# A change to a kernel

A Trainium2 kernel in raw Bass. Each change is traced through the code before it is run; then its result is given, and at the end why.

## The inputs

From the reference program:

~~~python
D_MODEL = 1024
BATCH = 1
SEQ = 256
DEPTH = 1
CHUNK = 64
Q_BLOCK = 128
N_MEM = 256
MIX_WIDTH = D_MODEL
FOX_WIDTH = MIX_WIDTH // 2
HGRN_WIDTH = MIX_WIDTH - FOX_WIDTH
FOX_HEAD_DIM = 64
FOX_HEADS = FOX_WIDTH // FOX_HEAD_DIM
HGRN_KEY_DIM = 128
HGRN_HEADS = HGRN_WIDTH // HGRN_KEY_DIM
HGRN_VAL_DIM = HGRN_WIDTH // HGRN_HEADS
X_HEADS = 4
X_HEAD_DIM = D_MODEL // X_HEADS
D_FF = 4 * D_MODEL
EPS = 1e-6
SPLITS = (FOX_WIDTH, FOX_WIDTH, FOX_WIDTH, FOX_HEADS, HGRN_WIDTH, HGRN_WIDTH, HGRN_WIDTH, HGRN_WIDTH)
IN_COLS = sum(SPLITS)
MEM_TOKENS = 256
N_MEM_HEADS = 4
DH_MEM = 128
MEM_WIDTH = N_MEM_HEADS * DH_MEM
N_DIFF_HEADS = 8
DH_DIFF = 64
DIFF_Q_WIDTH = N_DIFF_HEADS * 2 * DH_DIFF
DIFF_V_WIDTH = N_DIFF_HEADS * 2 * DH_DIFF
POOL_WINDOWS = (2, 4, 8, 16)
POOL_GROUPS = len(POOL_WINDOWS)
POOL_GROUP_WIDTH = 128
POOL_WIDTH = POOL_GROUPS * POOL_GROUP_WIDTH
N_BRANCHES = 3
D_FF_2 = 2816
CONV_WIDTH = 3
NORM_EPS = 1e-6
_drawn_inputs = setup_inputs
def setup_inputs(seed=0):
    out = dict(first_inputs(seed))
    for name, value in second_inputs(seed + 1).items():
        if name != "x":
            out[name + "_2"] = value
    return out
def setup_inputs(seed=0):
    import zlib
    import numpy as np
    out = dict(_drawn_inputs(seed))
    spreads = {}
    factors = {'norm_mix_g': 2.892,
     'hgrn_lb_logits': 8.0,
     'hgrn_norm_g': 5.323,
     'norm_x_g': 8.0,
     'norm_mem_g': 8.0,
     'lambda_q1_2': 64.0,
     'lambda_k1_2': 3.225,
     'lambda_q2_2': 22.04,
     'norm_mem_2': 8.0,
     'conv_b_2': 3.411,
     'norm_ff_g': 8.0,
     'lambda_k2_2': 8.0,
     'subln_g_2': 8.0,
     'pool_scale_2': 8.0}
    for name, (base, spread) in spreads.items():
        noise = np.random.default_rng([zlib.crc32(name.encode()), seed]).standard_normal(out[name].shape)
        drawn = base * np.exp(spread * noise) if base else spread * noise
        out[name] = __import__('jax').numpy.asarray(drawn.astype(out[name].dtype))
    for name, factor in factors.items():
        out[name] = (out[name] * factor).astype(out[name].dtype)
    return out
~~~

## The kernel

This version passes the check below. Parts that the changes do not touch are left out, as marked.

~~~python
from contextlib import ExitStack
import concourse.bass as bass
from concourse import mybir
F32 = mybir.dt.float32
F32R = mybir.dt.float32r
U32 = mybir.dt.uint32
BF16 = mybir.dt.bfloat16
ALU = mybir.AluOpType
ACT = mybir.ActivationFunctionType
AX = mybir.AxisListType.X
P = 128
D = 1024
KT = D // P
T = 256
TT = T // P
# ... lines 16 to 20 left out
NT2 = FF2 // P
RING = 3
SLAB = 2048
NEG = -1e30
EPS = 1e-6
# ... lines 26 to 30 left out
def plan(w):
    slabs, first = [], {}
    def cols(name, wt, c0, n, nk=8, c=256, evac="act", k0=0):
        first[name] = len(slabs)
# ... lines 35 to 38 left out
        first[name] = len(slabs)
# ... lines 40 to 44 left out
        first[name] = len(slabs)
# ... lines 46 to 83 left out
def two_blocks(nc, w, out):
# ... lines 85 to 88 left out
    slabs, first = plan(w)
    NS = len(slabs)
# ... lines 91 to 98 left out
    with ExitStack() as ctx:
        def sem(name):
            return ctx.enter_context(nc.semaphore(name))
# ... lines 102 to 106 left out
        whi = sb("whi", [P, RING, SLAB], F32R)
# ... lines 108 to 111 left out
        xn = sb("xn", [P, TT, D])
        junk = sb("junk", [P, 512], BF16)
        kmT = sb("kmT", [P, 4, T])
        vm = sb("vm", [P, TT, 512])
        ident = sb("ident", [P, P])
        cols = sb("cols", [P, 256])
        negF = sb("negF", [P, T], F32R)
        pick = sb("pick", [P, FOX_H], F32R)
        dg = sb("dg", [P, TT, P])
        ss = sb("ss", [P, 10, 2, 2])
        rs = sb("rs", [P, 10, 2])
        half_neg = sb("half_neg", [P, 16])
# ... lines 124 to 183 left out
        with ExitStack() as r5:
            gpost = sb("gpost", [P, D], at=r5)
            yhi = sb("yhi", [P, KT, T], F32R, at=r5)
            ylo = sb("ylo", [P, KT, T], F32R, at=r5)
            mixf = sb("mixf", [P, 512], at=r5)
            vhi = sb("vhi", [P, NT2, T], F32R, at=r5)
            vlo = sb("vlo", [P, NT2, T], F32R, at=r5)
# ... lines 191 to 193 left out
        tb = ctx.enter_context(nc.psum_tensor("tb", [P, 4, 512], F32))
        acc = ctx.enter_context(nc.psum_tensor("acc", [P, 2, TT, 512], F32))
        names = ["norm_mix_g", "norm_x_g", "norm_mem_g", "norm_ff_g", "norm_mix_pre_2", "norm_mem_2", "norm_ffn_pre_2"]
        C = {n: 8 * i + (8 if i else 0) for i, n in enumerate(names)}
        C["pool_scale_2"], C["lb"], C["hgrn_norm_g"], C["subln_g_2"], C["conv_b_2"] = 64, 8, 68, 69, 70
        C["final_norm_g"], C["conv_w_2"] = 114, 122
        NC0, NCW = 122, 132
        raw_landed = [sem(f"raw_landed{i}") for i in range(RING)]
        hi_ready, lo_ready, slab_done = sem("hi_ready"), sem("lo_ready"), sem("slab_done")
        act_emptied, dve_emptied = sem("act_emptied"), sem("dve_emptied")
        x_in = [sem(f"x_in{q}") for q in range(4)]
        first_rows_in, piece_hi, piece_lo = sem("first_rows_in"), sem("piece_hi"), sem("piece_lo")
        piece_in = {(r, p): sem(f"piece_in{r}_{p}") for r in range(RING) for p in range(3)}
        spread_made, spread_kept, x_scaled = sem("spread_made"), sem("spread_kept"), sem("x_scaled")
        rows_in, lam_in, bias_in, mem_in, mem2_in = (sem(n) for n in "rows_in lam_in bias_in mem_in mem2_in".split())
        pw_in, gfin_in, gpost_in, gpost2_in, stored = (sem(n) for n in "pw_in gfin_in gpost_in gpost2_in stored".split())
        act_link, dve_link, pool_link = sem("act_link"), sem("dve_link"), sem("pool_link")
        warm_ready = sem("warm_ready")
# ... lines 212 to 217 stand in the diff
        hg = sems("hg", "ln sf sq qs d e z prod merged out sq2 ss rs rec rd gsig gg kk")
        fx = sems("fx", "z l F")
        fox = sems("fox", "scores read max exp p pt ptc pv pvhi pvlo")
        cr = sems("cr", "scores max exp p pt ptc pv pvhi pvlo")
        df = sems("df", "scores read max exp p pt ptc pv o")
        me = sems("me", "scores max exp p pt ptc pv pvhi pvlo")
        ffn = sems("ffn", "sq hi lo")
        pl = sems("pl", "ready mm hi lo")
        lamx, oss, ors, gx, gates_ready, h_ready, post_made = (
            sem(n) for n in "lamx oss ors gx gates_ready h_ready post_made".split())
        mix = sems("mix", "f hi lo")
        cvs = sems("cvs", "base tap1 y gelu f hi lo")
        FILL, g0 = {}, 0
        BY_TILE = ("h4",)
# ... lines 232 to 234 left out
        NORM = {n: i for i, n in enumerate(["x", "mem", "mem2", "h1", "h2", "h3", "x2", "mix", "h4", "end"])}
        SRC = {n: 4 * i for i, n in enumerate(["h1", "h2", "x2", "h4", "end"])}
        SS = {n: 4 * i for i, n in enumerate(["x", "mem", "mem2", "h1", "h2", "h3", None, "mix", "h4", "end"])}
        RS = {n: 2 * i for i, n in enumerate(["x", "mem", "mem2", "h1", "h2", "h3", "mix", "h4", "end"])}
        DG = {n: 2 * i for i, n in enumerate(["mem", "mem2", "h4"])}
# ... lines 240 to 245 left out
        QUARTERS = [(t, c) for t in range(TT) for c in range(2)]
# ... lines 247 to 255 left out
        def wait_quarter(engine, n, q):
            if q < 3:
                engine.wait_ge(part_done, PARTS[n] + q + 1)
            else:
                engine.wait_ge(slab_done, n + 1)
        LEVELS = 9
        def slab(t, n, nk):
            return t[:, n % RING, :nk * slabs[n][3]].rearrange("p (k c) -> p k c", k=nk)
# ... lines 264 to 267 left out
        def low_slab(n, nk):
            return low(n).rearrange("p (k c) -> p k c", k=nk)
        def fill_steps(name):
            g0, n = FILL[name]
            if name not in BY_TILE:
                return [(g0 + g + 1, g, slice(0, T)) for g in range(n)]
            return [(g0 + 4 * t + g + 1, g, slice(t * P, t * P + P)) for t in range(TT) for g in range(4)]
        def fill_bank(name, g):
            b = BANKS[name][g % len(BANKS[name])]
            return tb[:, b, :] if b < 4 else acc[:, (b - 4) // 2, b % 2, :]
        def cross_bank(i):
# ... lines 279 to 284 stand in the diff
            w = slabs[n][2] * slabs[n][3] // PIECES[n]
            return slice(p * w, p * w + w)
        def turn_steps(name, q):
            t, c = BY_HALF[q]
            return [(FILL[name][0] + 2 * q + j + 1, 2 * c + j, turn_bank(2 * q + j), slice(t * P, t * P + P)) for j in range(2)]
        def turn_bank(step):
            return tb[:, 2 + step % 4, :] if step % 4 < 2 else acc[:, 0, step % 2, :]
        factor_r = dg[:, :, :].rearrange("p t c -> p (t c)")
        both_r = dg[:, :, :].rearrange("p (a t) c -> p a (t c)", a=1).broadcast_to([P, 2, T])
        def quarter(t, q, order=QUARTERS):
            tt, c = order[q]
            return t[:, tt, c * 512:c * 512 + 512]
# ... lines 297 to 299 left out
        START = {"x": 16, "rec": 32, "h1": 16, "h2": 16, "x2": 16, "a": 16, "h4": 16}
        def home(room, name):
            return room[:, START[name]:START[name] + KT * T].rearrange("p (k t) -> p k t", k=KT)
        XHI = {n: home(xhi_room, n) for n in START}
        XLO = {n: home(xlo_room, n) for n in START}
        block = ctx.enter_context(nc.Block())
        @block.sync
        def _(sp):
            def load(n, src=None, wait=None):
                if n >= RING:
                    sp.wait_ge(lo_ready, n - RING + 1 if wait is None else wait)
# ... lines 311 to 321 left out
            def loop(name, src, iters):
                n0 = first[name]
# ... lines 324 to 326 left out
            def load_x(q):
                t, c = QUARTERS[q]
                sp.dma_start(quarter(h, q), w["x"][t * P:t * P + P, c * 512:c * 512 + 512]).then_inc(x_in[q], 16)
            def load_piece(n, p):
# ... lines 331 to 336 left out
                sp.dma_start(slab(raw, n, nk)[:, k, :], ap[:, k, :]).then_inc(landed_at, 16)
# ... lines 338 to 346 left out
            for n in names[1:]:
                sp.dma_start(fs[C[n]:C[n] + 8, 0, 0:P], w[n].rearrange("a (k p) -> (a k) p", p=P)).then_inc(rows_in, 16)
# ... lines 349 to 360 left out
            for i, n in enumerate(("lambda_q1_2", "lambda_k1_2", "lambda_q2_2", "lambda_k2_2")):
                sp.dma_start(fpt[:, 0, 64 * i:64 * i + 64], w[n].broadcast_to([P, 64])).then_inc(lam_in, 16)
# ... lines 363 to 381 left out
        def _(pool):
# ... lines 383 to 402 left out
            def diagonal(name, t):
                if DG[name] and t == 0:
                    pool.wait_ge(fil["t"], sum(FILL[[m for m in DG if DG[m] == DG[name] - 2][0]]))
                k = NORM[name]
                pool.wait_ge(nrm["rs"], RS[name] + t + 1)
                pool.tensor_scalar(dg[:, t, :], ident[:, :], rs[:, k, t:t + 1], None, ALU.mult).then_inc(nrm["dg"], 1)
            def rms(name):
                k = NORM[name]
                for t in range(TT):
                    pool.wait_ge(nrm["ss"], SS[name] + 2 * t + 2)
                    link(pool.tensor_scalar(rs[:, k, t:t + 1], ss[:, k, t, 0:1], ss[:, k, t, 1:2], EPS, ALU.add, ALU.add))
                    pool.tensor_tensor(rs[:, k, t:t + 1], rs[:, k, t:t + 1], half_neg[:, 0:1], ALU.pow).then_inc(nrm["rs"], 1)
                    if name in DG:
                        diagonal(name, t)
            def scale_cross():
# ... lines 418 to 422 left out
                pool.tensor_scalar(rden[:, 0, 2:4], rs[:, k, :], -1.0, None, ALU.mult).then_inc(nrm["rs"], 2)
            def square_scale():
                k = NORM["h2"]
                pool.wait_ge(nrm["ss"], SS["h2"] + 4)
# ... lines 427 to 429 left out
                pool.tensor_tensor(rs[:, k, :], rs[:, k, :], rs[:, k, :], ALU.mult).then_inc(nrm["rs"], 2)
            def gain_fin():
                pool.wait_ge(gfin_in, 16)
                for q, (t, c) in enumerate(BY_HALF):
                    pool.wait_ge(nrm["src"], SRC["x2"] + q + 1)
                    pool.tensor_tensor(quarter(xn, q, BY_HALF), quarter(h, q, BY_HALF), gbc[:, c * 512:c * 512 + 512], ALU.mult)\
                        .then_inc(gained_fin, 1)
            def rms_twice(name):
                k = NORM[name]
                pool.wait_ge(nrm["ss"], SS[name] + 8)
# ... lines 440 to 448 left out
                pool.tensor_scalar(rden[:, 2, 2:4], both, -(P ** -0.5), None, ALU.mult).then_inc(nrm["rs"], 2)
# ... lines 450 to 456 left out
            pool.sem_inc(consts_ready, 1)
            pool.wait_ge(fil["t"], FILL["x"][0] + 4)
            pool.dma_start(xn[:, :, :], w["mem"].rearrange("(t p) c -> p t c", p=P)).then_inc(mem_in, 16)
# ... lines 460 to 470 left out
            pool.wait_ge(fil["t"], FILL["mem"][0] + 4)
            pool.dma_start(xn[:, :, :], w["mem_2"].rearrange("(t p) c -> p t c", p=P)).then_inc(mem2_in, 16)
# ... lines 473 to 485 left out
            pool.wait_ge(hg["ss"], 1)
            link(pool.tensor_scalar(small[:, 8:16], small[:, 0:8], 1.0 / P, EPS, ALU.mult, ALU.add))
            pool.tensor_tensor(small[:, 8:16], small[:, 8:16], half_neg[:, 0:8], ALU.pow).then_inc(hg["rs"], 1)
# ... lines 489 to 505 left out
            pool.sem_inc(consts_ready, 1)
            pool.wait_ge(dve_emptied, dve_evacs[first["up"] + 1])
            for g, win in enumerate(POOL_W):
# ... lines 509 to 511 left out
                    link(pool.tensor_tensor(dst[:, PAD:], src[:, PAD:], src[:, PAD - width:PAD + T - width], ALU.add))
                    src, width, b = dst, 2 * width, 1 - b
                n = win - 1
                dst = uw[:, b, :]
                pool.tensor_scalar(dst[:, PAD + n:], src[:, PAD + n:], 1.0 / win, 0.0, ALU.mult, ALU.add)
                link(pool.tensor_tensor(dst[:, PAD:PAD + n], src[:, PAD:PAD + n], rcnt[:, 0:n], ALU.mult))
                link(pool.tensor_tensor(upad[:, g, PAD:], dst[:, PAD:], upad[:, g, PAD:], ALU.subtract))
            pool.sem_inc(pl["ready"], 1)
            pool.wait_ge(oss, 1)
            link(pool.tensor_scalar(small[:, 32:48], small[:, 16:32], 1.0 / P, EPS, ALU.mult, ALU.add))
# ... lines 522 to 531 stand in the diff
                pe.matmul(o, a_hi, b_hi, start=start, stop=False)
                pe.matmul(o, a_hi, b_lo, start=False, stop=False)
                return pe.matmul(o, a_lo, b_hi, start=False, stop=stop)
            def split_ready(n, value=None):
                pe.wait_ge(hi_ready, n + 1 if value is None else value)
                pe.wait_ge(lo_ready, n + 1 if value is None else value)
            def emptied(n):
                if slabs[n][4] == "act":
                    pe.wait_ge(act_emptied, act_evacs[n])
                else:
                    pe.wait_ge(dve_emptied, dve_evacs[n])
            def t_slab(n, hi, lo, bank, value=None, fresh=None):
                split_ready(n, value)
                nk = slabs[n][2]
                a_hi, a_lo = slab(whi, n, nk), low_slab(n, nk)
                for c in range(slabs[n][3] // P):
                    o = tb[:, bank + c // 2, (c % 2) * T:(c % 2) * T + T]
                    for k in range(nk):
                        if fresh and c == 0 and k % 2 == 0:
                            pe.wait_ge(fil["lo"], sum(FILL[fresh]) - 3 + k // 2)
                        last = mm3(o, a_hi[:, k, c * P:(c + 1) * P], a_lo[:, k, c * P:(c + 1) * P],
                                   hi[:, k, :], lo[:, k, :], k == 0, k == nk - 1)
                last.then_inc(slab_done, 1)
            def half_slab(n, hi, lo, k0, pair):
                split_ready(n)
                b_hi, b_lo = slab(whi, n, 4), low_slab(n, 4)
                for t in range(TT):
                    o = acc[:, pair, t, :]
                    for k in range(4):
                        a = (k0 + k, slice(t * P, t * P + P))
                        last = mm3(o, hi[:, a[0], a[1]], lo[:, a[0], a[1]], b_hi[:, k, :], b_lo[:, k, :],
                                   k0 + k == 0, k0 + k == 7)
                last.then_inc(slab_done, 1)
            def row_slab(n, hi, lo, k0, nk_all):
                split_ready(n)
                b_hi, b_lo = slab(whi, n, 2), low_slab(n, 2)
                for t in range(TT):
                    for c in range(2):
                        o = acc[:, c, t, :]
                        for k in range(2):
                            a = slice(t * P, t * P + P)
                            last = mm3(o, hi[:, k0 + k, a], lo[:, k0 + k, a], b_hi[:, k, c * 512:c * 512 + 512],
                                       b_lo[:, k, c * 512:c * 512 + 512], k0 + k == 0, k0 + k == nk_all - 1)
# ... lines 575 to 580 stand in the diff
                        pe.wait_ge(fil["lo"], count - len(BANKS[name]))
                    o = fill_bank(name, g)
                    for k in range(2):
                        for t in range(TT):
                            last = pe.transpose(o[:, k * T + t * P:k * T + t * P + P],
                                                src[:, t, (g * 2 + k) * P:(g * 2 + k + 1) * P], ident[:, :])
                    last.then_inc(fil["t"], 1)
            def fill_norm(name, src):
                g0 = FILL[name][0]
                if g0:
                    pe.wait_ge(fil["lo"], g0)
                for t in range(TT):
                    pe.wait_ge(nrm["dg"], DG[name] + t + 1)
                    for g in range(4):
                        if name in BY_TILE and t:
                            pe.wait_ge(fil["lo"], g0 + g + 1)
                        for k in range(2):
                            f = 2 * g + k
                            last = pe.matmul(fill_bank(name, g)[:, k * T + t * P:k * T + t * P + P], src[:, t, f * P:f * P + P],
                                             dg[:, t, :], start=True, stop=True)
                        if name in BY_TILE or t:
                            last.then_inc(fil["t"], 1)
            def turn(name, q):
                pe.wait_ge(nrm["src"], SRC[name] + q + 1)
                if q >= 2:
                    pe.wait_ge(fil["lo"], FILL[name][0] + 2 * q - 2)
                t = BY_HALF[q][0]
                for _, g, bank, _ in turn_steps(name, q):
                    for k in range(2):
                        last = pe.transpose(bank[:, k * P:k * P + P], h[:, t, (2 * g + k) * P:(2 * g + k + 1) * P], ident[:, :])
                    last.then_inc(fil["t"], 1)
            def last_row_slab(name, hi, lo, k0=6):
                n = TURNED[name]
                split_ready(n)
                b_hi, b_lo = slab(whi, n, 2), low_slab(n, 2)
                for q, (t, c) in enumerate(BY_HALF):
# ... lines 617 to 619 left out
                    last.then_inc(part_done if q < 3 else slab_done, 1)
                    if q:
                        turn(name, q - 1)
            def first_slab(name, bank):
# ... lines 624 to 626 left out
                def half(c, half_k):
                    for k in range(4 * half_k, 4 * half_k + 4):
                        if c == 0 and k % 2 == 0:
                            pe.wait_ge(fil["lo"], FILL[name][0] + (3, 4, 7, 8)[k // 2])
# ... lines 631 to 638 left out
                half(1, 1).then_inc(slab_done, 1)
            def filled(name):
                g0, n = FILL[name]
                pe.wait_ge(fil["hi"], g0 + n)
                pe.wait_ge(fil["lo"], g0 + n)
            def keep_clock(n, bank=tb[:, 3, 0:P]):
                for _ in range(n):
                    pe.transpose(bank, ident[:, :], ident[:, :])
# ... lines 647 to 652 left out
            pe.transpose(acc[:, 0, 0, 0:16], fs[0:16, 0, 0:P], ident[0:16, 0:16]).then_inc(cols_t, 1)
            for g in range(4):
# ... lines 655 to 663 left out
                last.then_inc(fil["t"], 1)
            def piece_slab(n):
                nk, w = slabs[n][2], slabs[n][2] // PIECES[n]
                a_hi, a_lo, x_hi, x_lo = slab(whi, n, nk), low_slab(n, nk), XHI["x"], XLO["x"]
                for p in range(PIECES[n]):
# ... lines 669 to 673 left out
                    if n == 0:
                        pe.wait_ge(fil["lo"], p + 1)
# ... lines 676 to 679 left out
                last.then_inc(slab_done, 1)
# ... lines 681 to 888 left out
            def t_loop(name, iters, fresh):
                n0 = first[name]
# ... lines 891 to 898 left out
            n0 = first["w1"] + 1
# ... lines 900 to 1013 left out
            pe.wait_ge(gx, 1)
            pe.wait_ge(me["pvlo"], 4)
            fill_rows("a", xn)
            for j in range(2):
                emptied(first["pb"] + 1 - j)
                t_slab(first["mb"] + j, ohi, olo, 2 * j)
            filled("a")
            emptied(first["mb"])
            for j in range(4):
# ... lines 1023 to 1042 stand in the diff
            def link(ins):
                count[0] += 1
                ins.then_inc(act_link, 1)
                act.wait_ge(act_link, count[0])
            def hi(n, value=None):
                if n >= NS:
                    return
                if value is None:
                    act.wait_ge(raw_landed[n % RING], landed[n])
                    if n >= RING:
                        act.wait_ge(slab_done, n - RING + 1)
                else:
                    act.wait_ge(raw_landed[n % RING], value[0])
                    act.wait_ge(slab_done, value[1])
                m = slabs[n][2] * slabs[n][3]
                act.activation(whi[:, n % RING, :m], raw[:, n % RING, :m], ACT.Copy).then_inc(hi_ready, 1)
            def loop_hi(i, n):
                hi(n, (i * (landed[n] - landed[n - RING]) + landed[n], i * RING + (n - RING + 1)))
            def empty(n, out, func=ACT.Copy, src=None, **kw):
                act.wait_ge(slab_done, n + 1)
# ... lines 1063 to 1065 left out
            def sumsq(name, src, quarters=range(4), of=None, counted=None):
                k = NORM[name]
                for q in quarters:
                    if of is not None:
                        wait_quarter(act, of, q)
                    elif name in SRC:
                        act.wait_ge(nrm["src"], SRC[name] + q + 1)
                    count = SS[name] + q if counted is None else counted
                    if count:
                        act.wait_ge(nrm["ss"], count)
                    order = BY_HALF if name in TURNED else QUARTERS
                    t, c = order[q]
                    s = acc[:, c, t, :] if of is not None else quarter(src, q, order)
                    act.activation(junk[:, :], s, ACT.Square, scale=D ** -0.5, accum_out=ss[:, k, t, c:c + 1]).then_inc(nrm["ss"], 1)
            def fill(name, dst, gain, k0=0, shared=False):
                for count, g, cut in fill_steps(name):
                    act.wait_ge(fil["t"], count)
                    o = fill_bank(name, g).rearrange("p (k t) -> p k t", k=2)
                    for k in range(2):
                        kt = k0 + g * 2 + k
                        c = gain if shared else gain + kt
                        last = act.activation(dst[:, kt, cut], o[:, k, cut], ACT.Copy, scale=cols[:, c:c + 1])
                    last.then_inc(fil["hi"], 1)
            def turned(name, q, gain):
                for count, g, bank, cut in turn_steps(name, q):
                    act.wait_ge(fil["t"], count)
                    for k in range(2):
                        kt = 2 * g + k
                        last = act.activation(XHI[name][:, kt, cut], bank[:, k * P:k * P + P], ACT.Copy,
                                              scale=cols[:, gain + kt:gain + kt + 1])
                    last.then_inc(fil["hi"], 1)
# ... lines 1097 to 1100 left out
            def hi_piece(n, p):
                if n >= RING and p == 0:
                    act.wait_ge(slab_done, n - RING + 1)
# ... lines 1104 to 1107 left out
                cut = piece_cut(n, p)
                act.activation(whi[:, n % RING, cut], raw[:, n % RING, cut], ACT.Copy)\
                    .then_inc(hi_ready if p == PIECES[n] - 1 else piece_hi, 1)
            def turn_x(g):
                act.wait_ge(fil["t"], g + 1)
                for k in range(2):
                    kt = 2 * g + k
                    last = act.activation(XHI["x"][:, kt, :], fill_bank("x", g)[:, k * T:k * T + T], ACT.Copy,
                                          scale=cols[:, C["norm_mix_g"] + kt:C["norm_mix_g"] + kt + 1])
                last.then_inc(fil["hi"], 1)
            def empty_pair(n, one, two, scale=1.0):
                act.wait_ge(slab_done, n + 1)
                act.activation(one, tb[:, X_BANK[n], 0:T], ACT.Copy, scale=scale)
                act.activation(two, second_bank(n), ACT.Copy, scale=scale).then_inc(act_emptied, 1)
# ... lines 1122 to 1254 left out
            def cross_exp(i):
                act.wait_ge(cr["max"], i + 1)
                for t in range(TT):
                    o = cross_bank(i)[:, t * T:t * T + T]
                    last = act.activation(cs[:, i, t * T:t * T + T], o, ACT.Exp, bias=nmx[:, i, t:t + 1],
                                          scale=rs[:, NORM["h1"], t:t + 1], accum_out=den[:, i, t:t + 1])
# ... lines 1261 to 1305 left out
            n0 = first["w1"]
# ... lines 1307 to 1316 left out
            n0 = first["w2"]
# ... lines 1318 to 1322 left out
            def square_sum(k, src, q, made, value, place):
                t, c = BY_HALF[q]
                act.wait_ge(made, value)
                act.wait_ge(nrm["ss"], SS["h3"] + place)
                act.activation(junk[:, :], quarter(src, q, BY_HALF), ACT.Square, scale=D ** -0.5,
                               accum_out=ss[:, k, t, c:c + 1]).then_inc(nrm["ss"], 1)
# ... lines 1329 to 1339 left out
            act.activation(factor_r, acc[:, 1, 1, 0:T], ACT.Copy).then_inc(factor_kept, 1)
            for n in range(first["qd"] + 2, first["vd"]):
                hi(n + RING)
            for j in range(4):
                n = first["vd"] + j
                if j == 3:
                    act.wait_ge(slab_done, n + 1)
# ... lines 1347 to 1357 left out
            def diff_copy(i):
# ... lines 1359 to 1361 left out
                act.activation(dpt[:, :], acc[:, 0, 0, 0:384], ACT.Copy).then_inc(df["ptc"], 1)
# ... lines 1363 to 1373 left out
            def mem_copy(i):
# ... lines 1375 to 1377 left out
                act.activation(mpt[:, :], acc[:, 1, 1, :], ACT.Copy).then_inc(me["ptc"], 1)
            def mem_hi(i):
                act.wait_ge(me["pv"], i + 1)
                act.activation(ohi[:, i, :], acc[:, 0, 1, 0:T], ACT.Copy).then_inc(me["pvhi"], 1)
            for i in range(14):
                n = first["qm"] + i
                if i < 2:
                    empty(n, qmT[:, 2 * i:2 * i + 2, :], ACT.Copy, tbank(n)).then_inc(act_emptied, 1)
# ... lines 1386 to 1398 left out
                if i >= 10:
                    s = gates[:, 4 * (i - 10):4 * (i - 9), :]
                    act.wait_ge(dve_emptied, dve_evacs[first["ga"] + 7])
                    act.activation(s, s, ACT.Sigmoid)
                    s = gates[:, 2 * i - 4:2 * i - 2, :]
                    act.wait_ge(dve_emptied, dve_evacs[n])
                    act.activation(s, s, ACT.Sigmoid).then_inc(gates_ready, 1)
                if i == 2:
                    act.wait_ge(pl["mm"], 1)
                    for g in range(4):
                        c = C["pool_scale_2"] + g
                        last = act.activation(phi[:, g, :], acc[:, 1, g // 2, (g % 2) * T:(g % 2) * T + T], ACT.Copy, scale=cols[:, c:c + 1])
                    last.then_inc(pl["hi"], 1)
            hi(first["pb"] + RING)
            fill("a", XHI["a"], C["subln_g_2"], shared=True)
            hi(first["pb"] + 1 + RING)
            for j in range(2):
                hi(first["mb"] + j + RING)
            def mix_hi(j):
                act.wait_ge(mix["f"], j + 1)
                act.activation(yhi[:, 2 * j:2 * j + 2, :], mixf[:, :], ACT.Copy).then_inc(mix["hi"], 1)
            for j in range(4):
                hi(first["ab"] + j + RING)
# ... lines 1422 to 1430 stand in the diff
                act.wait_ge(slab_done, done)
                for g in range(2):
                    a = C["conv_w_2"] + 2 * 44 + g * NT2
                    c = C["conv_b_2"] + g * NT2
                    last = act.activation(cy[:, b, g, :], tb[:, b, g * T:g * T + T], ACT.Identity,
                                          scale=cols[:, bass.ds(j + a, 1)], bias=cols[:, bass.ds(j + c, 1)])
                last.then_inc(cvs["base"], 1)
            def conv_gelu(b, k):
                act.wait_ge(cvs["y"], k)
                act.activation(cg[:, :], cy[:, b, 0, :], ACT.Gelu_apprx_tanh).then_inc(cvs["gelu"], 1)
            def conv_hi(j, k):
                act.wait_ge(cvs["f"], k)
                act.activation(vhi[:, bass.ds(j, 1), :], cf[:, :], ACT.Copy).then_inc(cvs["hi"], 1)
            n0 = first["cv"]
            act.activation(small[:, 0:1], half_neg[:, 0:1], ACT.Gelu_apprx_tanh)
            conv_base(0, n0 + 1, 0)
            hi(n0 + RING)
            with act.Fori(0, 7) as i:
                for u in range(RING):
                    conv_base((u + 1) % RING, i * RING + (n0 + u + 2), i * RING + (u + 1))
                    conv_gelu(u, i * RING + (u + 1))
                    loop_hi(i, n0 + u + 1 + RING)
                    conv_hi(i * RING + u, i * RING + (u + 1))
            conv_gelu(0, 22)
# ... lines 1455 to 1461 stand in the diff
            act.wait_ge(stored, 64)
        @block.vector
        def _(dve):
            count = [0]
            def link(ins):
                count[0] += 1
                ins.then_inc(dve_link, 1)
                dve.wait_ge(dve_link, count[0])
            def lo(n, value=None):
                if n >= NS:
                    return
                dve.wait_ge(hi_ready, n + 1 if value is None else value)
                m = slabs[n][2] * slabs[n][3]
                dve.tensor_tensor(low(n), raw[:, n % RING, :m], whi[:, n % RING, :m].bitcast(F32),
                                  ALU.subtract).then_inc(lo_ready, 1)
            def loop_lo(i, n):
                lo(n, i * RING + (n + 1))
            def fill(name, dst_hi, dst, gain, k0=0, shared=False):
                for count, g, cut in fill_steps(name):
                    dve.wait_ge(fil["hi"], count)
                    o = fill_bank(name, g).rearrange("p (k t) -> p k t", k=2)
                    for k in range(2):
                        kt = k0 + g * 2 + k
                        c = gain if shared else gain + kt
                        last = dve.scalar_tensor_tensor(dst[:, kt, cut], o[:, k, cut], cols[:, c:c + 1],
                                                        dst_hi[:, kt, cut].bitcast(F32), ALU.mult, ALU.subtract)
                    last.then_inc(fil["lo"], 1)
            def tbank(n):
                return tb[:, n % 2, :]
            def turned(name, q, gain):
                for count, g, bank, cut in turn_steps(name, q):
                    dve.wait_ge(fil["hi"], count)
# ... lines 1494 to 1498 left out
                    last.then_inc(fil["lo"], 1)
            def residual(name, gain, scale=None):
                def add(q):
# ... lines 1502 to 1504 left out
                    if scale is None:
                        dve.tensor_tensor(hq, acc[:, c, t, :], hq, ALU.add).then_inc(nrm["src"], 1)
                    else:
                        dve.scalar_tensor_tensor(hq, acc[:, c, t, :], scale[:, t:t + 1], hq, ALU.mult, ALU.add)\
                            .then_inc(nrm["src"], 1)
# ... lines 1510 to 1515 left out
                dve.wait_ge(nrm["src"], SRC[name] + 4)
                dve.sem_inc(dve_emptied, 1)
# ... lines 1518 to 1522 left out
            dve.tensor_copy(cols[:, 0:16], acc[:, 0, 0, 0:16]).then_inc(cols_ready, 1)
            dve.wait_ge(cols_ready, 1)
            dve.tensor_tensor(small[:, 48:52], cols[:, C["lb"]:C["lb"] + 4], cols[:, C["lb"] + 4:C["lb"] + 8],
                              ALU.subtract).then_inc(lb_ready, 1)
            def lo_piece(n, p):
                last = p == PIECES[n] - 1
                dve.wait_ge(hi_ready if last else piece_hi, n + 1 if last else pieces_before[n] + p + 1)
                cut = piece_cut(n, p)
                dve.tensor_tensor(low(n)[:, cut], raw[:, n % RING, cut], whi[:, n % RING, cut].bitcast(F32), ALU.subtract)\
                    .then_inc(lo_ready if last else piece_lo, 1)
            def turn_x(g):
                dve.wait_ge(fil["hi"], g + 1)
# ... lines 1535 to 1539 left out
                last.then_inc(fil["lo"], 1)
# ... lines 1541 to 1553 left out
            dve.tensor_copy(cols[:, 16:NC0 + NCW], tb[:, 3, 16:NC0 + NCW]).then_inc(cols_ready, 1)
# ... lines 1555 to 1767 left out
                dve.tensor_tensor(dst, sq[:, :], src_hi.bitcast(F32), ALU.subtract).then_inc(ffn["lo"], 1)
                dve.wait_ge(ffn["lo"], k)
            n0 = first["w1"]
# ... lines 1771 to 1781 left out
            n0 = first["w2"]
# ... lines 1783 to 1899 left out
            def times_gate(n, bank, g, width):
                dve.wait_ge(slab_done, n + 1)
# ... lines 1902 to 1905 left out
                dve.sem_inc(dve_emptied, 1)
# ... lines 1907 to 1911 left out
            for j in range(2):
                times_gate(first["mb"] + j, 2 * j, 16 + 4 * j, 1024)
                lo(first["mb"] + j + RING)
                a, b = slice((8 + 4 * j) * T, (12 + 4 * j) * T), slice((16 + 4 * j) * T, (20 + 4 * j) * T)
                link(dve.tensor_tensor(gt[:, a], gt[:, a], gt[:, b], ALU.add))
            for j in range(4):
                times_gate(first["ab"] + j, j % 2, 2 * j, 512)
                a, b = slice(2 * j * T, (2 * j + 2) * T), slice((8 + 2 * j) * T, (10 + 2 * j) * T)
                dve.tensor_tensor(mixf[:, :], gt[:, a], gt[:, b], ALU.add).then_inc(mix["f"], 1)
                lo(first["ab"] + j + RING)
                dve.wait_ge(mix["hi"], j + 1)
                dve.tensor_tensor(ylo[:, 2 * j:2 * j + 2, :], mixf[:, :].rearrange("p (k t) -> p k t", k=2),
# ... lines 1924 to 1954 stand in the diff
            def conv_taps(b, j, k):
                dve.wait_ge(cvs["base"], k)
                for g in range(2):
                    c = C["conv_w_2"] + 44 + g * NT2
                    last = dve.scalar_tensor_tensor(cy[:, b, g, 1:], tb[:, b, g * T:g * T + T - 1],
                                                    cols[:, bass.ds(j + c, 1)], cy[:, b, g, 1:], ALU.mult, ALU.add)
                last.then_inc(cvs["tap1"], 1)
                dve.wait_ge(cvs["tap1"], k)
                for g in range(2):
                    c = C["conv_w_2"] + g * NT2
                    last = dve.scalar_tensor_tensor(cy[:, b, g, 2:], tb[:, b, g * T:g * T + T - 2],
                                                    cols[:, bass.ds(j + c, 1)], cy[:, b, g, 2:], ALU.mult, ALU.add)
                last.then_inc(cvs["y"], 1)
            def conv_product(b, k):
                dve.wait_ge(cvs["gelu"], k)
                dve.tensor_tensor(cf[:, :], cg[:, :], cy[:, b, 1, :], ALU.mult).then_inc(cvs["f"], 1)
            def conv_lo(j, k):
                dve.wait_ge(cvs["hi"], k)
                s = bass.ds(j, 1)
                dve.tensor_tensor(vlo[:, s, :], cf[:, :].rearrange("p (a t) -> p a t", a=1), vhi[:, s, :].bitcast(F32),
                                  ALU.subtract).then_inc(cvs["lo"], 1)
                dve.wait_ge(cvs["lo"], k)
            conv_taps(0, 0, 1)
            dve.wait_ge(cvs["y"], 1)
            dve.sem_inc(dve_emptied, 1)
            lo(n0 + RING)
            with dve.Fori(0, 6) as i:
                for u in range(RING):
                    conv_taps((u + 1) % RING, i * RING + (u + 1), i * RING + (u + 2))
                    conv_product(u, i * RING + (u + 1))
                    dve.wait_ge(cvs["y"], i * RING + (u + 2))
                    dve.sem_inc(dve_emptied, 1)
                    loop_lo(i, n0 + u + 1 + RING)
                    conv_lo(i * RING + u, i * RING + (u + 1))
            for j in range(18, 21):
                conv_taps((j + 1) % RING, j + 1, j + 2)
                conv_product(j % RING, j + 1)
                dve.wait_ge(cvs["y"], j + 2)
                dve.sem_inc(dve_emptied, 1)
                lo(n0 + j + 1 + RING)
                conv_lo(j, j + 1)
            conv_product(0, 22)
# ... lines 1997 to 2003 stand in the diff
         "pool_w_2", "pool_scale_2", "w_pool_branch_2", "norm_mem_2", "w_mem_kv_2", "w_mem_branch_2", "w_out_2",
         "norm_mix_post_2", "norm_ffn_pre_2", "w_up_2", "conv_w_2", "conv_b_2", "w_down_2", "norm_ffn_post_2"]
def kernel(**inputs):
    import numpy as np
    import concourse.bacc as bacc
    from concourse import mybir as _mybir
    from concourse.bass_utils import run_bass_kernel_spmd
    nc = bacc.Bacc("TRN2", target_bir_lowering=False, num_devices=1)
    arrays, w = {}, {}
# ... lines 2013 to 2019 left out
~~~

## The check

Each version is built for the chip and then run in the instruction-level simulator with its race detector on. The run must end, and the outputs must be finite and agree with the reference within bounds. A version can fail by a data race, a semaphore race, a deadlock, NaN or inf, wrong values, a read of memory that it has not written, or a refusal by the build. The simulator fills memory that was never written with NaN and refuses most reads of bytes that still belong to an earlier tile.

## Change 1, to the kernel above

~~~diff
--- before.py
+++ after.py
@@ -212,6 +212,7 @@
         consts_ready, cols_t, cols_ready, lam_ready, lb_ready = (
             sem(n) for n in "consts_ready cols_t cols_ready lam_ready lb_ready".split())
         nrm = sems("nrm", "src ss rs dg")
+        tail_sum, tail_rs = sem("tail_sum"), sem("tail_rs")
         part_done, gained_fin, factor_made, factor_kept = (
             sem(n) for n in "part_done gained_fin factor_made factor_kept".split())
         fil = sems("fil", "t hi lo")
@@ -279,6 +280,18 @@
             return acc[:, 0, i, :] if i < 2 else tb[:, i, :]
         def cross_pt_bank(i):
             return acc[:, 1, i, :] if i < 2 else tb[:, (first["xq"] + i) % 2, :]
+        TAIL = {s: i + 1 for i, s in enumerate([("mix", 0), ("h4", 0), ("mix", 1), ("h4", 1), ("end", 0), ("end", 1)])}
+        TAIL_SS = {s: SS["mix"] + i + 1 for i, s in enumerate(
+            [("mix", 0), ("mix", 1), ("h4", 0), ("h4", 1), ("mix", 2), ("mix", 3), ("h4", 2), ("h4", 3),
+             ("end", 0), ("end", 1), ("end", 2), ("end", 3)])}
+        def h4_part(t, g):
+            if t == 0:
+                bank, s = tb[:, g // 2, :], (g % 2) * T
+            else:
+                bank, s = acc[:, g // 2, 0, :] if g % 2 else tb[:, 2 + g // 2, :], 0
+            return bank[:, s:s + T].rearrange("p (k t) -> p k t", k=2)
+        def h4_turned(t, g):
+            return FILL["h4"][0] + (4 + g + 1 if t else g - g % 2 + 2)
         def second_bank(n):
             return acc[:, X_BANK[n] // 2, X_BANK[n] % 2, 0:T]
         def piece_cut(n, p):
@@ -522,10 +535,12 @@
             pool.tensor_tensor(small[:, 32:48], small[:, 32:48], half_neg[:, :], ALU.pow).then_inc(ors, 1)
             pool.wait_ge(df["scores"], 8)
             pool.dma_start(gpost[:, :], w["norm_mix_post_2"].broadcast_to([P, D])).then_inc(gpost_in, 16)
-            rms("mix")
-            rms("h4")
-            pool.dma_start(gpost[:, :], w["norm_ffn_post_2"].broadcast_to([P, D])).then_inc(gpost2_in, 16)
-            rms("end")
+            for s in TAIL:
+                if s == ("end", 0):
+                    pool.dma_start(gpost[:, :], w["norm_ffn_post_2"].broadcast_to([P, D])).then_inc(gpost2_in, 16)
+                r = rs[:, NORM[s[0]], s[1]:s[1] + 1]
+                pool.wait_ge(tail_sum, TAIL[s])
+                pool.tensor_tensor(r, r, half_neg[:, 0:1], ALU.pow).then_inc(tail_rs, 1)
         @block.tensor
         def _(pe):
             def mm3(o, a_hi, a_lo, b_hi, b_lo, start, stop):
@@ -575,6 +590,22 @@
                         if n in PARTS and (t, c) != (1, 1):
                             last.then_inc(part_done, 1)
                 last.then_inc(slab_done, 1)
+            def tile_slabs(n0, hi, lo, k0):
+                for t in range(TT):
+                    for n in (n0, n0 + 1):
+                        if t == 0:
+                            split_ready(n)
+                        b_hi, b_lo, kn = slab(whi, n, 2), low_slab(n, 2), k0 + 2 * (n - n0)
+                        for c in range(2):
+                            w = slice(c * 512, c * 512 + 512)
+                            for k in range(2):
+                                a = slice(t * P, t * P + P)
+                                last = mm3(acc[:, c, t, :], hi[:, kn + k, a], lo[:, kn + k, a], b_hi[:, k, w], b_lo[:, k, w],
+                                           False, n > n0 and k == 1)
+                            if n > n0 and (t, c) != (1, 1):
+                                last.then_inc(part_done, 1)
+                        if t:
+                            last.then_inc(slab_done, 1)
             def fill_rows(name, src):
                 for count, g, _ in fill_steps(name):
                     if g >= len(BANKS[name]):
@@ -1023,20 +1054,31 @@
                 if j >= 2:
                     emptied(first["ab"] + j - 2)
                 t_slab(first["ab"] + j, XHI["a"], XLO["a"], j % 2)
-            for j in range(4):
+            for j in range(2):
                 pe.wait_ge(mix["lo"], j + 1)
                 row_slab(first["w3"] + j, yhi, ylo, 2 * j, 8)
+            pe.wait_ge(mix["lo"], 4)
+            tile_slabs(first["w3"] + 2, yhi, ylo, 4)
             emptied(first["ab"] + 3)
-            keep_clock(46)
-            fill_norm("h4", h)
+            for t in range(TT):
+                if t:
+                    keep_clock(27, acc[:, 0, 0, 0:P])
+                pe.wait_ge(nrm["dg"], DG["h4"] + t + 1)
+                for g in range(4):
+                    for k in range(2):
+                        last = pe.matmul(h4_part(t, g)[:, k, :], h[:, t, (2 * g + k) * P:(2 * g + k + 1) * P], dg[:, t, :],
+                                         start=True, stop=True)
+                    last.then_inc(fil["t"], 1)
             t_loop("cv", 7, "h4")
             n = first["cv"] + 21
             pe.wait_ge(dve_emptied, dve_evacs[n - RING])
             t_slab(n, XHI["h4"], XLO["h4"], 0)
             pe.wait_ge(dve_emptied, dve_evacs[first["w3"] + 3])
-            for j in range(NT2 // 2):
+            for j in range(NT2 // 2 - 2):
                 pe.wait_ge(cvs["lo"], 2 * j + 2)
                 row_slab(first["wd"] + j, vhi, vlo, 2 * j, NT2)
+            pe.wait_ge(cvs["lo"], NT2)
+            tile_slabs(NS - 2, vhi, vlo, NT2 - 4)
         @block.scalar
         def _(act):
             count = [0]
@@ -1422,9 +1464,32 @@
                 mix_hi(j)
             for j in range(2):
                 hi(first["w3"] + j + RING)
-            sumsq("mix", acc, of=first["w3"] + 3)
-            sumsq("h4", h)
-            fill("h4", XHI["h4"], C["norm_ffn_pre_2"])
+            def h4_hi(t, pairs):
+                for g in pairs:
+                    act.wait_ge(fil["t"], h4_turned(t, g))
+                    for k in range(2):
+                        c = C["norm_ffn_pre_2"] + 2 * g + k
+                        last = act.activation(XHI["h4"][:, 2 * g + k, t * P:t * P + P], h4_part(t, g)[:, k, :], ACT.Copy,
+                                              scale=cols[:, c:c + 1])
+                    last.then_inc(fil["hi"], 1)
+            def tail_sums(name, src, of=None):
+                for q in src:
+                    if of is not None:
+                        wait_quarter(act, of, q)
+                    else:
+                        act.wait_ge(nrm["src"], SRC[name] + q + 1)
+                    act.wait_ge(nrm["ss"], TAIL_SS[name, q] - 1)
+                    t, c = QUARTERS[q]
+                    s = quarter(h, q) if of is None else acc[:, c, t, :]
+                    act.activation(junk[:, :], s, ACT.Square, scale=D ** -0.5, accum_out=ss[:, NORM[name], t, c:c + 1])\
+                        .then_inc(nrm["ss"], 1)
+            tail_sums("mix", (0, 1), of=first["w3"] + 3)
+            tail_sums("h4", (0, 1))
+            tail_sums("mix", (2, 3), of=first["w3"] + 3)
+            h4_hi(0, (0, 1))
+            tail_sums("h4", (2, 3))
+            h4_hi(0, (2, 3))
+            h4_hi(1, range(4))
             for j in (2, 3):
                 hi(first["w3"] + j + RING)
             def conv_base(b, done, j):
@@ -1455,7 +1520,7 @@
             conv_hi(21, 22)
             for j in range(NT2 // 2):
                 hi(first["wd"] + j + RING)
-            sumsq("end", acc, of=NS - 1)
+            tail_sums("end", range(4), of=NS - 1)
             for q, (t, c) in enumerate(QUARTERS):
                 act.wait_ge(nrm["src"], SRC["end"] + q + 1)
                 act.dma_start(out[0, t * P:t * P + P, c * 512:c * 512 + 512], quarter(h, q)).then_inc(stored, 16)
@@ -1924,31 +1989,53 @@
                                   yhi[:, 2 * j:2 * j + 2, :].bitcast(F32), ALU.subtract).then_inc(mix["lo"], 1)
             for j in range(2):
                 lo(first["w3"] + j + RING)
-            def post_norm(name, to, gain_in):
-                k, made = NORM[name], 4 if name == "end" else 0
-                def gained(q):
-                    dve.wait_ge(nrm["ss"], SS[name] + q + 1)
-                    t, c = QUARTERS[q]
-                    dve.tensor_tensor(quarter(xn, q), acc[:, c, t, :], gpost[:, c * 512:c * 512 + 512], ALU.mult)\
-                        .then_inc(post_made, 1)
-                def added(t):
-                    dve.wait_ge(nrm["rs"], RS[name] + t + 1)
-                    for q in (2 * t, 2 * t + 1):
-                        dve.wait_ge(post_made, made + q + 1)
-                        dve.scalar_tensor_tensor(quarter(h, q), quarter(xn, q), rs[:, k, t:t + 1], quarter(h, q), ALU.mult, ALU.add)\
-                            .then_inc(nrm["src"], 1)
-                dve.wait_ge(gain_in, 16)
-                for q in range(3):
-                    gained(q)
-                added(0)
-                gained(3)
-                dve.wait_ge(post_made, made + 4)
-                dve.sem_inc(dve_emptied, 1)
-                added(1)
+            def gained(name, q):
+                dve.wait_ge(nrm["ss"], TAIL_SS[name, q])
+                t, c = QUARTERS[q]
+                dve.tensor_tensor(acc[:, c, t, :], acc[:, c, t, :], gpost[:, c * 512:c * 512 + 512], ALU.mult)\
+                    .then_inc(post_made, 1)
+            def summed(name, t):
+                k = NORM[name]
+                dve.wait_ge(nrm["ss"], TAIL_SS[name, 2 * t + 1])
+                dve.tensor_scalar(rs[:, k, t:t + 1], ss[:, k, t, 0:1], ss[:, k, t, 1:2], EPS, ALU.add, ALU.add).then_inc(tail_sum, 1)
+            def added(name, t):
+                dve.wait_ge(tail_rs, TAIL[name, t])
+                for q in (2 * t, 2 * t + 1):
+                    dve.wait_ge(post_made, q + 1 + (4 if name == "end" else 0))
+                    dve.scalar_tensor_tensor(quarter(h, q), acc[:, QUARTERS[q][1], t, :], rs[:, NORM[name], t:t + 1], quarter(h, q),
+                                             ALU.mult, ALU.add).then_inc(nrm["src"], 1)
+            def diagonal(t):
+                dve.wait_ge(tail_rs, TAIL["h4", t])
+                dve.tensor_scalar(dg[:, t, :], ident[:, :], rs[:, NORM["h4"], t:t + 1], None, ALU.mult).then_inc(nrm["dg"], 1)
+            def h4_lo(t, pairs):
+                for g in pairs:
+                    dve.wait_ge(fil["hi"], FILL["h4"][0] + 4 * t + g + 1)
+                    for k in range(2):
+                        c, cut = C["norm_ffn_pre_2"] + 2 * g + k, slice(t * P, t * P + P)
+                        last = dve.scalar_tensor_tensor(XLO["h4"][:, 2 * g + k, cut], h4_part(t, g)[:, k, :], cols[:, c:c + 1],
+                                                        XHI["h4"][:, 2 * g + k, cut].bitcast(F32), ALU.mult, ALU.subtract)
+                    last.then_inc(fil["lo"], 1)
             dve.wait_ge(fil["t"], FILL["a"][0] + 4)
             dve.wait_ge(h_ready, 1)
-            post_norm("mix", "h4", gpost_in)
-            fill("h4", XHI["h4"], XLO["h4"], C["norm_ffn_pre_2"])
+            dve.wait_ge(gpost_in, 16)
+            gained("mix", 0)
+            gained("mix", 1)
+            summed("mix", 0)
+            added("mix", 0)
+            summed("h4", 0)
+            diagonal(0)
+            gained("mix", 2)
+            summed("mix", 1)
+            gained("mix", 3)
+            added("mix", 1)
+            dve.wait_ge(nrm["src"], SRC["h4"] + 4)
+            dve.sem_inc(dve_emptied, 1)
+            h4_lo(0, (0, 1))
+            summed("h4", 1)
+            h4_lo(0, (2,))
+            diagonal(1)
+            h4_lo(0, (3,))
+            h4_lo(1, range(4))
             for j in (2, 3):
                 lo(first["w3"] + j + RING)
             n0 = first["cv"]
@@ -1997,7 +2084,15 @@
             conv_lo(21, 22)
             for j in range(NT2 // 2):
                 lo(first["wd"] + j + RING)
-            post_norm("end", "end", gpost2_in)
+            dve.wait_ge(gpost2_in, 16)
+            gained("end", 0)
+            gained("end", 1)
+            summed("end", 0)
+            added("end", 0)
+            gained("end", 2)
+            summed("end", 1)
+            gained("end", 3)
+            added("end", 1)
 NAMES = ["x", "mem", "norm_mix_g", "w_in", "fox_f_bias", "hgrn_lb_logits", "hgrn_norm_g", "w_out", "norm_x_g",
          "norm_mem_g", "w_xq", "w_xkv", "w_xo", "norm_ff_g", "w1", "w2", "final_norm_g", "mem_2", "norm_mix_pre_2",
          "w_in_2", "lambda_q1_2", "lambda_k1_2", "lambda_q2_2", "lambda_k2_2", "subln_g_2", "w_attn_branch_2",
~~~

### Trace

1. Hunks in order.
 - Semaphores: adds `tail_sum`, `tail_rs`.
 - Helpers: `TAIL`, `TAIL_SS`, `h4_part` (banks tb0 to tb3, acc[0,0], acc[1,0]), `h4_turned`.
 - Pool: the three `rms` calls become six `pow` steps; the second `gpost` DMA moves.
 - PE: `tile_slabs` added, used for w3+2, w3+3 and NS-2, NS-1; `fill_norm("h4")` becomes an inline loop; `keep_clock` goes to acc[0,0].
 - ACT: `h4_hi` and `tail_sums` replace `sumsq` and `fill`.
 - DVE: `post_norm` and `fill` become `gained`, `summed`, `added`, `diagonal`, `h4_lo`; `gained` now writes `acc` in place.

2. `nrm["ss"]` counts. `SS["mix"]` is 4*7 = 28. TAIL_SS gives mix0,1 = 29,30; h4 0,1 = 31,32; mix2,3 = 33,34; h4 2,3 = 35,36; end = 37 to 40. ACT issues mix (0,1), h4 (0,1), mix (2,3), h4 (2,3), end: the same order. Each waits for its value minus one, so the rewrites of `junk` are chained too.

3. `tail_sum` and `tail_rs`. DVE calls `summed` for mix0, h4 0, mix1, h4 1, end0, end1, which is TAIL 1 to 6. Pool walks TAIL in that order. Each `rs` column is written by DVE, rewritten by Pool after `tail_sum`, and read by DVE after `tail_rs`. Every column therefore has a writer before its first read. Pool's `pow` uses SBUF operands only. The `tensor_scalar` on DVE has one pointer scalar and EPS, the operand form Pool had.

4. PE `tile_slabs(w3+2, k0=4)`. Trip t=0: slab w3+2 adds k=4,5 to acc[0,0] and acc[1,0]; w3+3 adds k=6,7 and increments `part_done` after each of the two banks. Trip t=1: w3+2 adds to acc[c,1] and increments `slab_done`; w3+3 increments `part_done` once at c=0 and `slab_done` at the end. That is three parts and two `slab_done`s in slab order, as `wait_quarter` wants. Does `start=False` lack an opening matmul? `row_slab(w3+0)` has `k0 + k == 0` on all four banks, and row slab 0 of wd likewise. For wd, 9 row slabs cover k 0..17 and `tile_slabs` starts at 18, ending at 21.

5. Can holding two slabs stall the ring? `hi(w3+3)` needs `slab_done` for w3+0 and `hi(w3+4)` needs w3+1; both are row slabs completed earlier. `hi(w3+5)` and `hi(w3+6)` come after all h4 work. `mix["lo"] >= 4` depends on DVE's ab loop, which `lo` calls up to w3+2 feed without needing w3+2 or w3+3 done. No cycle.

6. In-place `gained`: one PSUM input (acc), `gpost` in SBUF, fp32 output to PSUM. The Trainium skill's page on PSUM allows VectorE one tensor input from PSUM and 4-byte writes, so this is legal; `added` also has one PSUM input. `gained` waits for the quarter's own `nrm["ss"]`, so ACT has finished with that bank, and ACT itself waited for PE's part. PE at that time works on other acc banks. `added` waits `post_made` q+1, plus 4 for end, matching eight increments in order.

7. PE reuse of acc[0,0] and acc[1,0]. `keep_clock(27, acc[:, 0, 0, 0:P])` runs after the t=0 matmuls, which waited `nrm["dg"] >= DG["h4"]+1` = 5. That increment is `diagonal(0)`, needing `tail_rs` 2, needing `summed("h4",0)`, needing ACT's h4 sums, which waited for `added("mix",0)` through `nrm["src"]`. So the last DVE read of both banks precedes. tb0 and tb1 are released by `emptied(first["ab"] + 3)`; tb2 and tb3 by the earlier mb evacuations in the same DVE stream.

8. The moved `diagonal` loses Pool's wait on `fil["t"]` for mem2. DVE has already passed `dve.wait_ge(fil["t"], FILL["a"][0] + 4)`, a later count, which puts PE's old reads of `dg` first. `factor_r` also lives in `dg`; its readers are left out of the text, so that order is not fully visible.

9. Order of the h4 copies. ACT g=0 and g=1 of t=0 wait F+2, g=2 and 3 wait F+4: both halves of a bank are complete before ACT reads it. t=1 uses one bank per g, waiting F+5 to F+8. DVE `h4_lo` waits `fil["hi"]` at F+4t+g+1, matching the ACT order. XHI["h4"] overlays XHI["a"], but `fil["t"]` F+2 follows PE's ab reads on the same queue.

10. Do ACT and DVE meet on tb0? ACT signals g=0, then reads g=1 from cols T..2T of tb0, while `h4_lo(0, (0, 1))` may read g=0 from cols 0..T at that moment. Nothing orders these two reads; g=2 and g=3 on tb1 repeat this. The PSUM page says that read against read in one bank and quadrant collides on silicon. No byte is written by either, so it is no data hazard. Whether the race detector counts read pairs is not settled by the printed lines; this stays as the open exposure.

11. Deadlock walk. DVE mix0 sums lead to Pool, then `added`; ACT h4 0,1 follows; DVE `summed("h4",0)` and `diagonal(0)`; PE t=0. ACT mix 2,3, then `h4_hi(0,(0,1))` needs only PE t=0. DVE `added("mix",1)` needs ACT 34, already before `h4_hi`. ACT h4 2,3 needs that `added`. DVE `h4_lo(0,(0,1))` needs hi F+2, done; `summed("h4",1)` needs 36; g=2 needs ACT F+3; `diagonal(1)` lets PE t=1 go. All advance.

12. After h4: the first cv slab waits `fil["lo"]` sum-3+k//2, that is F+5 to F+8 with eight steps, so every t=0 read of tb0 is over before it is rewritten, and tb2 follows F+8. `dve_emptied` for w3+3 is still one increment, after `nrm["src"]` 16. The final one after end is dropped; no printed wait needs it.

13. `gpost` overwrite. Pool issues the DMA after `tail_sum` 4. `summed("h4",1)` follows `added("mix",1)`, which waited `post_made` 4, so all four `gpost` reads are complete. DVE waits `gpost2_in` before `gained("end",0)`.

14. Weighing. Counts, bank reuse and gain reload close. The riskiest new write, PE over acc[0,0], closes at `pe.wait_ge(nrm["dg"], DG["h4"] + t + 1)`. The remaining doubt is the unordered ACT/DVE read pair in tb0 and tb1, which would surface as a bank conflict if read pairs count. The forecast is a pass, with B as the alternative.

Verdict before the run: it passes the check (chance of passing: 66 in 100).

### Result

The version failed with a data race.

~~~text
PsumBankConflict: PSUM bank conflict (core 0): DVE READ(tb) and the earlier Activation READ(tb) both use PSUM bank 0, partitions 0-31, and nothing orders them: the earlier instruction is Activation instruction #482 and engine DVE is only synchronized with Activation instructions through #480.
Prior Instruction I-6903 : ACT Activation out=[dt.float32r@xhi_set+784:[[2112, 128], [1, 128]]] in=[dt.float32@tb_set+384:[[2048, 128], [1, 128]], 0, dt.float32@cols_set+59:[[256, 128], [1, 1]], 0] func=ActivationFunctionType.Copy  update:S[fil_hi]++1
Current Instruction I-8300 : DVE TensorScalarPtr wait:S[fil_hi]>=43 out=[dt.float32r@xlo_set+16:[[2112, 128], [1, 128]]] in=[dt.float32@tb_set:[[2048, 128], [1, 128]], dt.float32@cols_set+56:[[256, 128], [1, 1]], dt.float32@xhi_set+16:[[2112, 128], [1, 128]]] op0=AluOpType.mult reverse0=False op1=AluOpType.subtract reverse1=False apply_transpose=False is_tensor_scalar_addr=False is_scalar_tensor_tensor=True is_tensor_tensor_scan=False negate_second_output=False 
~~~

## Trying a fix

Step 10 found this: I-6903 reads `tb` from 384, which is g=1, k=1, while I-8300 reads g=0 after only `fil_hi` 43. `h4_lo` must wait for both ACT copies of a shared bank; `h4_turned` supplies that count, mending tb1 too.

~~~diff
--- before.py
+++ after.py
@@ -2010,5 +2010,5 @@
             def h4_lo(t, pairs):
                 for g in pairs:
-                    dve.wait_ge(fil["hi"], FILL["h4"][0] + 4 * t + g + 1)
+                    dve.wait_ge(fil["hi"], h4_turned(t, g))
                     for k in range(2):
                         c, cut = C["norm_ffn_pre_2"] + 2 * g + k, slice(t * P, t * P + P)
~~~

For t=0 DVE now waits for F+2 on tb0 and F+4 on tb1, so ACT has left each bank. For t=1 the count stays F+5+g, with one bank per g. ACT reaches F+4 without needing PE's t=1 work, so `diagonal(1)` still comes and no cycle forms. The remaining risk is a later fault that the early stop hid, such as in the `end` tail or in left-out users of `dg`. Chance of passing: 86 in 100.

The patched version passed the check.

The run confirms that the new count orders the reads in tb0 and that no other fault shows in the simulator; the patched version was not run on a chip. It cures the fault. What it gives up is DVE's g=0 copy running beside ACT's g=1 copy, and g=2 beside g=3, an overlap within one bank that the hardware forbids. The tb1 half has no run of its own.

## Why change 1 failed

By the Trainium skill's page on PSUM, a ScalarE read and a VectorE read of one bank and quadrant must not overlap in time: that raises `PSUM_COLLISION` on a chip, with wrong data read.

Before the change, `fill_norm` made PE wait for `fil["lo"]` at `g0 + g + 1` before tile 1 of each step. ACT's next copy from that step's bank thus followed DVE's read. In the change, `h4_part` puts two steps of tile 0 in one bank, and nothing orders ACT's copy of the second step against DVE's copy of the first.

The trace in hindsight. Step 10 found the exact pair and noted tb1, then discounted both: "No byte is written by either, so it is no data hazard". The page that the step cites says otherwise: colliding readers mostly get wrong data.

Step 9 checked DVE's wait against ACT's signal order, but not against ACT's next read of the same bank. `h4_turned` rounds tile 0 up to the pair for ACT against PE; comparing the two counts would have shown that DVE lacked the same rounding.

Step 14 then ranked an unordered pair as a doubt and set a pass at 66. Among the deciding steps, 2, 7 and 13 hold.

To carry over. When two copy steps share a PSUM bank and quadrant, check each access by one engine against each access by the other, not just the pair that passes data. Each pair needs an order, and either engine may be the one that waits. An unordered pair of reads by ScalarE and VectorE counts as a conflict.
